# A change to a kernel

A Trainium2 kernel in raw Bass. Each change is traced through the code before it is run; then its result is given, and at the end why.

## The inputs

From the reference program:

~~~python
D_MODEL = 2048
BATCH = 1
SEQ = 256
DEPTH = 1
HEAD_DIM = 128
N_MEM = 256
GRID_W = 64
DIL_PAIRS = ((128, 1), (512, 4), (2048, 16))
A_HEADS_PER_GROUP = 2
A_HEADS = A_HEADS_PER_GROUP * len(DIL_PAIRS)
A_BLOCK = 64
B_Q_HEADS = 6
B_KV_HEADS = 2
B_QBLOCK = 128
ROPE_THETA = 10000.0
C_HEADS = 4
N_BRANCH = 3
REL_BUCKETS = 32
REL_MAX_DIST = 1024
D_FF = -(-8 * D_MODEL // (3 * 256)) * 256
EPS = 1e-6
NEG = -1e30
A_W = A_HEADS * HEAD_DIM
A_OUT_W = A_HEADS_PER_GROUP * HEAD_DIM
B_QW = B_Q_HEADS * HEAD_DIM
B_KVW = B_KV_HEADS * HEAD_DIM
C_W = C_HEADS * HEAD_DIM
IN_SPLITS = (A_W, A_W, A_W, B_QW, B_KVW, B_KVW, C_W, N_BRANCH * D_MODEL)
IN_W = sum(IN_SPLITS)
CHUNK = 64
Q_BLOCK = 2 * CHUNK
MIX_WIDTH = D_MODEL
ATTN_WIDTH = MIX_WIDTH // 2
ATTN_HEADS = 8
ATTN_HEAD_DIM = ATTN_WIDTH // ATTN_HEADS
LRU_WIDTH = MIX_WIDTH - ATTN_WIDTH
LRU_BLOCKS = 8
LRU_BLOCK_DIM = LRU_WIDTH // LRU_BLOCKS
CONV_WIDTH = 4
LRU_C = 8.0
OFF_Q = 0
OFF_K = OFF_Q + ATTN_WIDTH
N_ADA = 6
def setup_inputs(seed=0):
    out = dict(first_inputs(seed))
    for name, value in second_inputs(seed + 1).items():
        if name != "x":
            out[name + "_2"] = value
    return out
def setup_inputs(seed=0):
    import zlib
    import numpy as np
    out = dict(_drawn_inputs(seed))
    spreads = {}
    factors = {'g_mix': 3.485,
     'g_qa': 5.034,
     'g_ka': 5.51,
     'g_qb': 6.414,
     'g_kb': 6.907,
     'g_mem': 5.092,
     'g_qc': 6.806,
     'g_kc': 7.192,
     'conv_b_2': 19.491,
     'lru_b_a_2': 64.0,
     'lru_b_x_2': 64.0,
     'g_attn_out_2': 105.819,
     'g_lru_out_2': 111.903,
     'g_ffn': 5.381,
     'b_ada_2': 4.89,
     'g_mix_2': 3.933,
     'g_ffn_2': 17.398}
    for name, (base, spread) in spreads.items():
        noise = np.random.default_rng([zlib.crc32(name.encode()), seed]).standard_normal(out[name].shape)
        drawn = base * np.exp(spread * noise) if base else spread * noise
        out[name] = __import__('jax').numpy.asarray(drawn.astype(out[name].dtype))
    for name, factor in factors.items():
        out[name] = (out[name] * factor).astype(out[name].dtype)
    return out
~~~

## The kernel

This version passes the check below. Parts that the changes do not touch are left out, as marked.

~~~python
import math
import numpy as np
import concourse.bass as bass
from concourse import mybir
F32 = mybir.dt.float32
F32R = mybir.dt.float32r
U32 = mybir.dt.uint32
ALU = mybir.AluOpType
ACT = mybir.ActivationFunctionType
AX = mybir.AxisListType
P = 128
D = 2048
SEQ = 256
TOK = SEQ // P
KT = D // P
HD = 128
EPS = 1e-6
NEG = -1e30
SCALE = 1.0 / math.sqrt(HD)
# ... lines 20 to 22 left out
D_FF = 5632
FF_GROUPS = D_FF // 512
ADA = 6 * D
# ... lines 26 to 33 left out
BUCKETS, MAX_DIST = 32, 1024
# ... lines 35 to 41 left out
Q_GATES = Q_HEADS + 8
Q_BRANCH = Q_GATES + 12
Q_WO = Q_BRANCH + 3
Q_FFN = Q_WO + 4
Q_IN2 = Q_FFN + 3 * FF_GROUPS
Q_OUT2 = Q_IN2 + 10
Q_PQ = Q_OUT2 + 4
Q_PEER = Q_PQ + 4
QUADS = Q_PEER + 2 * PEER_GROUPS
C_GMEM, C_GMIX, C_GFFN, C_GMIX2, C_GFFN2 = (16 * i for i in range(5))
# ... lines 52 to 60 left out
NCOLS = C_BF + 1
FOLD_MEM, FOLD_X, FOLD_O, FOLD_M, FOLD_FFN, FOLD_MIX2, FOLD_ATT, FOLD_LRU, FOLD_PEER = 0, 4, 8, 11, 15, 19, 23, 25, 27
def program(nc, t):
    base0 = 16512
    K = 1024
    def at(name, shape, dt, off):
        return nc.alloc_sbuf_tensor_at(name, shape, dt, offset=base0 + off)
    raw = at("raw", [P, 4, 2048], F32, 0)
    hi = at("hi", [P, 4, 2048], F32R, 32 * K)
    lo = at("lo", [P, 4, 2048], F32R, 64 * K)
    XO = 96 * K
    x = at("x", [P, TOK, D], F32, XO)
    hTh = at("hTh", [P, KT, SEQ], F32R, 112 * K)
    hTl = at("hTl", [P, KT, SEQ], F32R, 128 * K)
    A = 144 * K
    memraw = at("memraw", [P, TOK, D], F32, 112 * K)
    memTh = at("memTh", [P, KT, SEQ], F32R, A)
    memTl = at("memTl", [P, KT, SEQ], F32R, A + 16 * K)
# ... lines 79 to 83 left out
    rope = at("rope", [P, 2, TOK, HD], F32, A + 43 * K)
    stage = at("stage", [P, TOK, 512], F32, A + 45 * K)
    stage2 = at("stage2", [P, TOK, 512], F32, A + 49 * K)
    fold = at("fold", [P, 2, 4, SEQ], F32, A + 45 * K)
    probs = at("probs", [P, TOK, SEQ], F32, A + 45 * K)
    probsT = at("probsT", [P, TOK, SEQ], F32, A + 49 * K)
    gst = at("gst", [P, TOK, 512], F32, A + 53 * K)
    obuf = at("obuf", [P, TOK, HEADS, HD], F32, XO)
    tabs = at("tabs", [32, 6], F32, A + 38 * K)
    oneh = at("oneh", [32, 512], F32, A + 32 * K)
    dmask = at("dmask", [6, 512], F32, A + 34 * K)
    bvec = at("bvec", [6, 512], F32, A + 36 * K)
# ... lines 96 to 102 stand in the diff
    adaraw = at("adaraw", [P, 2, 2, 1024], F32, A)
    adaacc = at("adaacc", [P, 1024], F32, A + 16 * K)
# ... lines 105 to 129 left out
    mt2 = at("mt2", [P, TOK, 512], F32, A + 8 * K)
# ... lines 131 to 155 left out
    ga2 = at("ga2", [P, D], F32, A + 40 * K)
    gfin = at("gfin", [P, D], F32, A + 16 * K)
    CO = A + 57 * K
    ident = at("ident", [P, P], F32, CO)
    anti = at("anti", [P, P], F32, CO + 512)
    ones = at("ones", [P, P], F32, CO + 1 * K)
    iota = at("iota", [P, P], F32, CO + 1 * K + 512)
    cols = at("cols", [P, NCOLS], F32, CO + 2 * K)
    gb = at("gb", [P, 2, HD], F32, CO + 3 * K)
    causal = at("causal", [P, 384], F32, CO + 4 * K)
    small_at = [CO + 5 * K + 512]
    def small(name, shape, dt=F32):
        words = int(np.prod(shape[1:]))
        h = at(name, shape, dt, small_at[0])
# ... lines 170 to 175 stand in the diff
    cs = small("cs", [P, 16])
    modT = small("modT", [P, 4, 16])
    gmod = small("gmod", [P, 16])
    lam = small("lam", [P, 4, 8])
# ... lines 180 to 188 left out
    def pair(b):
        return ps[:, b:b + 2, :]
# ... lines 191 to 194 left out
    bias_d = nc.dram_tensor("bias_scratch", [6, 512], F32, kind="Internal").ap()
    gates_d = nc.dram_tensor("gates_scratch", [12, P, TOK * 512], F32, kind="Internal").ap()
    mod_d = nc.dram_tensor("mod_scratch", [ADA], F32, kind="Internal").ap()
# ... lines 198 to 201 left out
    def sem(name):
        if name not in sems:
            sems[name] = nc.alloc_semaphore(name)
        return sems[name]
    raw_in = [sem(f"raw_in{s}") for s in range(4)]
    hi_done, lo_done, piece_used = sem("hi_done"), sem("lo_done"), sem("piece_used")
    head_quads = [0, 2, 3, 4, 5, 6, 7]
    ADA_IN = [sem("ada_in0"), sem("ada_in1")]
# ... lines 210 to 223 stand in the diff
                load(t["w_merge"], n + Q_BRANCH, n)
            with sp.Fori(0, 3 * FF_GROUPS) as n:
                load(t["w_ffn"], n + Q_FFN, n)
            with sp.Fori(0, Q_PEER - Q_IN2) as n:
                load(t["w_second"], n + Q_IN2, n)
            with sp.Fori(0, 2 * PEER_GROUPS) as n:
                load(t["w_peer"], n + Q_PEER, n)
            sp.wait_ge(sem("final"), 2)
            sp.dma_start(t["out"].rearrange("(k p) d -> p k d", p=P), x[:]).then_inc(sem("out_st"), 16)
# ... lines 233 to 244 stand in the diff
            def load_hankel(h):
                if h >= 2:
                    pool.wait_ge(sem("att_s"), h - 1)
                src = bass.AP(bias_d.tensor, h * 512, [[1, P], [1, 384]])
                pool.dma_start(hank[:, h % 2, :], src).then_inc(sem(f"hank_in{h % 2}"), 16)
            load_hankel(0)
            load_hankel(1)
            def store_gates(c):
                pool.wait_ge(sem("chunk_out"), Q_GATES + c + 1)
                pool.dma_start(gates_d[c], gst[:].rearrange("p k n -> p (k n)")).then_inc(sem("gate_st"), 16)
            for n in range(48):
                if n % 3 == 0 and n // 3 + 2 < A_HEADS:
                    load_hankel(n // 3 + 2)
# ... lines 258 to 270 stand in the diff
            def ada_piece(a, j, first):
# ... lines 272 to 293 left out
            for k, part in enumerate((0, 1, 3, 4)):
# ... lines 295 to 301 stand in the diff
            pool.wait_ge(sem("fold_lo"), FOLD_ATT)
# ... lines 303 to 305 left out
            pool.wait_ge(sem("fold_tr"), FOLD_LRU)
# ... lines 307 to 319 stand in the diff
                    rest_piece(g + (Q_PEER + 1), s)
            def load_group(g, u):
                pool.dma_start(wc[:, u], (w_d[:, bass.ds(g * 512, 512)] if not isinstance(g, int) else
# ... lines 323 to 337 left out
            with pool.Fori(EARLY, PEER_GROUPS) as g:
                pool.wait_ge(sem("pmul"), g)
# ... lines 340 to 347 stand in the diff
            def round_piece(q, s):
                act.wait_ge(raw_in[s], 16 * q + 16)
# ... lines 350 to 384 stand in the diff
                    if n == 0:
                        act.wait_ge(sem("fold_lo"), FOLD_O)
                    else:
                        act.wait_ge(sem("head_tr"), n)
                    nc.scalar.copy(stage[:], pair(2 * (q % 2))).then_inc(sem("chunk_out"), 1)
                    act.wait_ge(sem("head_ms"), n + 1)
                    nc.scalar.activation(hss[:, 1, :], hss[:, 0, :], ACT.Sqrt).then_inc(sem("head_root"), 1)
                else:
                    if q == 1:
                        act.wait_ge(sem("bias_st"), 16)
                    dst = vC[:] if q == 1 else vAB[:, :, 4 * (q - 8):4 * (q - 8) + 4, :]
                    src = pair(2 * (q % 2)).rearrange("p k (h d) -> p k h d", d=HD)
# ... lines 397 to 418 left out
            for f in range(3):
                fold_hi(FOLD_O + f, oTh, 4 * f)
# ... lines 421 to 437 stand in the diff
                    act.wait_ge(sem("fmul"), g)
                nc.scalar.activation(gact[:], pair(0), ACT.Silu).then_inc(sem("silu"), 1)
            def gate_up_down(b, j):
                round_piece(3 * b + (Q_FFN + 2 + j // 4 + 1), j % 4)
# ... lines 442 to 449 left out
            with act.Fori(0, FF_GROUPS - 1) as b:
                for j in range(12):
                    gate_up_down(b, j)
                    if j == 1:
                        ffn_hi(b)
# ... lines 455 to 466 stand in the diff
            nc.scalar.activation(lam[:, 1, :], lam[:, 0, :], ACT.Exp).then_inc(sem("lam_e"), 1)
            for c in range(10):
                q = Q_IN2 + c
                for s in range(4):
                    round_piece(q + 1, s)
                act.wait_ge(piece_used, 4 * q + 4)
                if c < 8:
                    if c >= 1:
                        act.wait_ge(sem("in_tr"), c)
                    else:
                        act.wait_ge(sem("fold_lo"), FOLD_ATT)
# ... lines 478 to 522 left out
            nc.scalar.activation(rstd[:, 0, :], ssum[:], ACT.Sqrt).then_inc(sem("ms2_root"), 1)
# ... lines 524 to 530 left out
            nc.scalar.activation(lrs[:, 0, :], lrs[:, 0, :], ACT.Sqrt).then_inc(sem("lru_root"), 1)
            for f in range(2):
                fold_hi(FOLD_LRU + f, hTh, 8 + 4 * f)
# ... lines 534 to 543 stand in the diff
                    round_piece(q + 1, s)
                act.wait_ge(piece_used, 4 * q + 4)
                if c >= 1:
                    act.wait_ge(sem("pq_tr"), c)
                else:
                    act.wait_ge(sem("fold_lo"), FOLD_PEER + 4)
                nc.scalar.copy(stage[:], pair(2 * (c % 2))).then_inc(sem("pq_out"), 1)
            def gelu(g, u, out=True):
                act.wait_ge(piece_used, 4 * g + 4 * (Q_PEER + 1))
# ... lines 553 to 609 left out
            with act.Fori(EARLY - 1, PEER_GROUPS - 1) as b:
                for j in range(8):
# ... lines 612 to 614 left out
                    if j == 3:
                        act.wait_ge(piece_used, 8 * b + (4 * Q_PEER + 8))
# ... lines 617 to 628 stand in the diff
            def step(ins):
                seq[0] += 1
                ins.then_inc(sem("dve_seq"), 1)
                dve.wait_ge(sem("dve_seq"), seq[0])
            V = nc.vector
            def rest_piece(q, s):
                dve.wait_ge(hi_done, 4 * q + (s + 1))
                if not isinstance(q, int) or q >= 1:
                    dve.wait_ge(piece_used, 4 * q + (s - 3))
                V.tensor_tensor(lo[:, s, :], raw[:, s, :], hi[:, s, :].bitcast(F32), ALU.subtract).then_inc(lo_done, 1)
            def rest_quad(q):
                for s in range(4):
                    rest_piece(q, s)
            def fold_lo(f, dst, at0):
                dve.wait_ge(sem("fold_hi"), f + 1)
                V.tensor_tensor(dst[0][:, at0:at0 + 4, :], fold[:, f % 2], dst[1][:, at0:at0 + 4, :].bitcast(F32),
                                ALU.subtract).then_inc(sem("fold_lo"), 1)
            def fold_ready(f, turned):
                if turned is not None:
                    dve.wait_ge(sem("fold_tr"), turned)
# ... lines 649 to 659 stand in the diff
                    f = f0 + g
                    turned = f + 1 if f < FOLD_LRU else f - 1
                    fold_ready(f, turned)
                    for k in range(4):
                        kt = 4 * g + k
                        col = src[:, scale_at + kt:scale_at + kt + 1]
                        if shift is None:
                            ins = V.tensor_scalar(fold[:, f % 2, k], quarters(fold_bank(f))[:, k], col, None, ALU.mult)
                        else:
                            ins = V.tensor_scalar(fold[:, f % 2, k], quarters(fold_bank(f))[:, k], col,
                                                  modT[:, shift, kt:kt + 1], ALU.mult, ALU.add)
# ... lines 671 to 684 stand in the diff
                h8 = stage[:].rearrange("p k (h d) -> p (k h) d", d=HD)
                s8 = stage2[:].rearrange("p k (h d) -> p (k h) d", d=HD)
# ... lines 687 to 714 left out
            def head_out(q):
# ... lines 716 to 719 left out
                for k in range(4):
                    src = quarters(4)[:, k]
# ... lines 722 to 725 left out
                    if h < 16:
                        scale = 1.0 if 6 <= h < 12 else SCALE
                        ins = V.tensor_scalar(qkT[:, h], src, cols[:, C_HEAD + h:C_HEAD + h + 1], scale,
                                              ALU.mult, ALU.mult)
# ... lines 730 to 738 stand in the diff
                    head_norm(q)
            for n in range(48):
                q, s = divmod(4 * Q_GATES + n, 4)
                rest_piece(q + 1, s)
                h, part = divmod(n, 3)
# ... lines 744 to 778 left out
            V.tensor_tensor(obuf[:, :, 4:6, :], obuf[:, :, 4:6, :], obuf[:, :, 0:2, :], ALU.add)\
                .then_inc(sem("o_ready"), 1)
            for f in range(FOLD_O, FOLD_M):
# ... lines 782 to 795 stand in the diff
                V.tensor_scalar(fold[:, f % 2], quarters(fold_bank(f)), 0.5, None, ALU.mult).then_inc(sem("fold_t"), 1)
                fold_lo(f, (hTl, hTh), 4 * j)
# ... lines 798 to 808 stand in the diff
                    m = 2 * j + k
                    col = cs[:, m:m + 1]
                    src = adaraw[:, j % 2, k, :]
# ... lines 812 to 820 left out
            def ada_row(a, b):
                dve.wait_ge(sem("ada_mm"), a + 1)
                dve.wait_ge(sem("bada_in"), 16 * a + 16)
                for k in range(2):
                    V.tensor_tensor(modrow[0:1, 512 * k:512 * k + 512], ps[0:1, b + k, :],
                                    modrow[0:1, 512 * k:512 * k + 512], ALU.add).then_inc(sem("modrow"), 1)
            dve.wait_ge(sem("cs_done"), 1)
            for n in range(16):
                q, s = divmod(4 * Q_WO + n, 4)
                if s == 3:
                    dve.wait_ge(sem("x_back"), 16)
                    dve.wait_ge(piece_used, 4 * q + 4)
                    c = q - Q_WO
# ... lines 834 to 845 stand in the diff
                V.tensor_tensor(fact[:], gact[:], pair(2), ALU.mult).then_inc(sem("fmul"), 1)
            def ffn_lo(b):
                dve.wait_ge(sem("ffn_hi"), b + 1)
                V.tensor_tensor(factTl[:], quarters(4), factTh[:].bitcast(F32), ALU.subtract).then_inc(sem("ffn_lo"), 1)
            def ffn_down(b, s, used):
                dve.wait_ge(piece_used, used)
                if not isinstance(b, int):
                    dve.wait_ge(sem("x_sum"), 4 * b + (s + 1))
                xc = x[:, :, 512 * s:512 * s + 512]
                V.tensor_tensor(xc, xc, pair(6 if s % 2 == 0 else 0), ALU.add).then_inc(sem("x_sum"), 1)
            dve.sem_inc(sem("x_sum"), 1)
# ... lines 857 to 872 left out
            ffn_lo(FF_GROUPS - 1)
            for j in range(4):
# ... lines 875 to 885 stand in the diff
                step(V.tensor_scalar(z2, e, 2.0, None, ALU.add))
# ... lines 887 to 905 left out
                    dve.wait_ge(sem("fold_tr"), FOLD_ATT)
# ... lines 907 to 993 left out
                ins.then_inc(sem("fold_t"), 1)
# ... lines 995 to 999 left out
            for g in range(2):
# ... lines 1001 to 1006 left out
                ins.then_inc(sem("fold_t"), 1)
# ... lines 1008 to 1010 left out
            for c in range(4):
                q = Q_OUT2 + c
                rest_quad(q + 1)
                dve.wait_ge(piece_used, 4 * q + 4)
                cut = slice(512 * c, 512 * c + 512)
# ... lines 1016 to 1025 stand in the diff
            def scores_out(c):
                dve.wait_ge(sem("psc"), c + 1)
                if c == 0:
                    dve.wait_ge(sem("fold_tr"), FOLD_PEER + 4 - 2)
# ... lines 1030 to 1167 left out
                        peer_mul(b + 1, 0, gacc[:], 16 * b + 16 * (2 - EARLY + (EARLY + 1) // 2))
            peer_lo(PEER_GROUPS - 1, 0)
# ... lines 1170 to 1184 stand in the diff
        @block.tensor
        def _(pe):
# ... lines 1187 to 1191 left out
            def wide_piece(q, s, b, th=None, tl=None):
                th, tl = (hTh, hTl) if th is None else (th, tl)
                pe.wait_ge(lo_done, 4 * q + (s + 1))
                for k in range(4):
                    for m in range(TOK):
                        ins = split_products(ps[:, b + m, :], th, tl,
                                             (slice(None), 4 * s + k, slice(P * m, P * m + P)), s,
                                             slice(512 * k, 512 * k + 512), s == 0 and k == 0, s == 3 and k == 3)
                ins.then_inc(piece_used, 1)
            def down_piece(q, s, b, th, tl):
# ... lines 1202 to 1206 left out
                ins.then_inc(piece_used, 1)
# ... lines 1208 to 1212 left out
            def fold_turn(f, tiles):
                free = f if FOLD_M <= f < FOLD_FFN else f - 1
# ... lines 1215 to 1232 stand in the diff
                if n >= 1:
                    pe.wait_ge(sem("head_T"), n)
                else:
# ... lines 1236 to 1249 stand in the diff
            heads = [(h, 6 + h, h) for h in range(6)]
            heads += [(16 + j, 22 + j // 3, 6 + j // 3) for j in range(B_HEADS)]
            heads += [(12 + j, None, j) for j in range(C_HEADS)]
            for n in range(48):
# ... lines 1254 to 1257 left out
                h, part = divmod(n, 3)
# ... lines 1259 to 1298 left out
            pe.wait_ge(sem("fold_lo"), FOLD_M)
            pe.wait_ge(sem("chunk_out"), Q_BRANCH)
            def merged_turn(j):
                pe.wait_ge(sem("merge"), j + 1)
                fold_turn(FOLD_M + j, lambda k, m: merged[:, m, P * (4 * j + k):P * (4 * j + k) + P])
            for n in range(12):
                q, s = divmod(4 * Q_BRANCH + n, 4)
# ... lines 1306 to 1312 stand in the diff
                    for m in range(TOK):
# ... lines 1314 to 1323 stand in the diff
                    ins = T.matmul(ps[0:1, b + k, :], ones[:, 0:1], adaacc[:, 512 * k:512 * k + 512],
                                   start=True, stop=True)
                ins.then_inc(sem("ada_mm"), 1)
            for n in range(16):
                q, s = divmod(4 * Q_WO + n, 4)
# ... lines 1329 to 1340 stand in the diff
            def ffn_down(b, q, s):
                if s == 0:
                    pe.wait_ge(sem("ffn_lo"), b + 1)
                if s >= 2:
                    pe.wait_ge(sem("x_sum"), 4 * b + s)
# ... lines 1346 to 1353 stand in the diff
                for j in range(12):
                    q, s = 3 * b + (Q_FFN + 2 + j // 4), j % 4
                    if j == 0:
                        pe.wait_ge(sem("silu"), b + 1)
                        pe.wait_ge(sem("x_sum"), 4 * b + 1)
# ... lines 1359 to 1371 left out
            ffn_turn(FF_GROUPS - 1)
# ... lines 1373 to 1381 stand in the diff
                    pe.wait_ge(sem("fold_t"), FOLD_ATT)
# ... lines 1383 to 1388 left out
                turn(4, lambda k, m: stage[:, m, P * k:P * k + P]).then_inc(sem("in_tr"), 1)
# ... lines 1390 to 1397 stand in the diff
                    pe.wait_ge(sem("lw_in"), 32)
# ... lines 1399 to 1464 left out
            pe.wait_ge(sem("fold_lo"), FOLD_PEER)
            for c in range(4):
                if c >= 2:
# ... lines 1468 to 1475 stand in the diff
                    pe.wait_ge(sem("out2"), 4)
                    pe.wait_ge(sem("fold_t"), FOLD_PEER + 4)
# ... lines 1478 to 1490 left out
            for c in range(4):
# ... lines 1492 to 1500 stand in the diff
                    key_scores(c - 2)
            pe.wait_ge(sem("pq_out"), 3)
            wide_piece(Q_PEER, 0, 0)
# ... lines 1504 to 1585 left out
def _tables():
# ... lines 1587 to 1594 left out
    oneh = (bucket[None, :] == np.arange(BUCKETS)[:, None]).astype(np.float32)
    dmask = np.zeros((6, 512), np.float32)
# ... lines 1597 to 1604 left out
    rope = np.stack([cos, sin]).reshape(2, TOK, P, HD).transpose(2, 0, 1, 3)
    f = np.arange(384)[None, :] - P
    causal = np.where(f <= np.arange(P)[:, None], 0.0, NEG)
    sel = np.repeat(np.eye(8, dtype=np.float32)[:, :, None], SEQ, axis=2)
    return {"ident": eye, "anti": eye[::-1], "iota": np.tile(np.arange(P, dtype=np.float32), (P, 1)),
# ... lines 1610 to 1618 left out
def kernel(**inputs):
# ... lines 1620 to 1631 left out
    merge = np.concatenate([branch, _wide(v["w_o"][0])])
# ... lines 1633 to 1648 left out
    cols = np.zeros((P, NCOLS), np.float32)
# ... lines 1650 to 1676 left out
~~~

## The check

Each version is built for the chip and then run in the instruction-level simulator with its race detector on. The run must end, and the outputs must be finite and agree with the reference within bounds. A version can fail by a data race, a semaphore race, a deadlock, NaN or inf, wrong values, a read of memory that it has not written, or a refusal by the build. The simulator fills memory that was never written with NaN and refuses most reads of bytes that still belong to an earlier tile. The race detector takes semaphore waits and drains, with what follows from them, as order. Queue order serves between TensorE's matmuls and transposes, except in the row-tile case below; on another engine it does not order a compute instruction's write after an earlier compute instruction's read, whatever the distance. It also counts as data races, when nothing orders them, two engines on one PSUM bank and 32-partition quadrant, reads included; two matmuls from different row tiles of one tiling mode into one bank and quadrant; and two Pool instructions in which different Q7 cores both read or both write the same 16 partitions, the cores being counted from each operand's start partition. A wait on an engine's compute instruction covers its earlier compute instructions. Most reads of SBUF or PSUM bytes last written under another tensor's name are refused, padding included.

## Change 1, to the kernel above

~~~diff
--- before.py
+++ after.py
@@ -96,7 +96,7 @@
     oTh = at("oTh", [P, 12, SEQ], F32R, A)
     oTl = at("oTl", [P, 12, SEQ], F32R, A + 12 * K)
     merged = at("merged", [P, TOK, D], F32, A + 24 * K)
-    gl = at("gl", [P, 3, TOK, 512], F32, XO)
+    gl = at("gl", [P, 4, TOK, 512], F32, XO)
     mt0 = at("mt0", [P, TOK, 512], F32, A + 40 * K)
     mt1 = at("mt1", [P, TOK, 512], F32, A + 53 * K)
     xn = at("xn", [P, TOK, D], F32, A + 24 * K)
@@ -170,6 +170,7 @@
         small_at[0] += -(-words * 4 // 32) * 32
         return h
     ssum = small("ssum", [P, TOK])
+    sq = small("sq", [P, TOK, 4])
     rstd = small("rstd", [P, 2, TOK])
     hss = small("hss", [P, 3, 8])
     fs = small("fs", [P, TOK, 8])
@@ -210,14 +211,24 @@
     with nc.Block() as block:
         @block.sync
         def _(sp):
-            sp.dma_start(memraw[:], t["mem"].rearrange("(k p) d -> p k d", p=P)).then_inc(sem("mem_in"), 16)
-            sp.dma_start(x[:], t["x"].rearrange("(k p) d -> p k d", p=P)).then_inc(sem("x_in"), 16)
+            sp.dma_start(ident[:], t["ident"]).then_inc(sem("ident_in"), 16)
+            for c in range(4):
+                cut = slice(512 * c, 512 * c + 512)
+                sp.dma_start(memraw[:, :, cut], t["mem"].rearrange("(k p) d -> p k d", p=P)[:, :, cut])\
+                    .then_inc(sem(f"mem_in{c // 2}"), 16)
+            sp.dma_start(cols[:], t["cols"]).then_inc(sem("cols_in"), 16)
             def load(src, q, n):
                 for s in range(4):
                     if not isinstance(q, int) or q >= 1:
                         sp.wait_ge(lo_done, 4 * q + (s - 3))
                     sp.dma_start(raw[:, s, :], src[4 * n + s]).then_inc(raw_in[s], 16)
             load(t["w_first"], 0, 0)
+            sp.dma_start(x[:], t["x"].rearrange("(k p) d -> p k d", p=P)).then_inc(sem("x_in"), 16)
+            for dst, src in ((anti, "anti"), (cs, "c"), (iota, "iota"), (causal, "causal"), (tabs, "rel_bias"),
+                             (oneh, "oneh"), (dmask, "dmask"), (rope, "rope")):
+                sp.dma_start(dst[:], t[src]).then_inc(sem("const_in"), 16)
+            sp.dma_start(gb[:, 0, :], t["g_qb"].to_broadcast([P, HD])).then_inc(sem("const_in"), 16)
+            sp.dma_start(gb[:, 1, :], t["g_kb"].to_broadcast([P, HD])).then_inc(sem("const_in"), 16)
             with sp.Fori(1, Q_BRANCH) as n:
                 load(t["w_first"], n, n)
             with sp.Fori(0, Q_FFN - Q_BRANCH) as n:
@@ -233,12 +244,14 @@
             sp.wait_ge(sem("out_st"), 16)
         @block.gpsimd
         def _(pool):
-            for dst, src in ((ident, "ident"), (anti, "anti"), (cols, "cols"), (cs, "c"), (iota, "iota"),
-                             (causal, "causal"), (tabs, "rel_bias"), (oneh, "oneh"), (dmask, "dmask"),
-                             (rope, "rope")):
-                pool.dma_start(dst[:], t[src]).then_inc(sem("const_in"), 16)
-            pool.dma_start(gb[:, 0, :], t["g_qb"].to_broadcast([P, HD])).then_inc(sem("const_in"), 16)
-            pool.dma_start(gb[:, 1, :], t["g_kb"].to_broadcast([P, HD])).then_inc(sem("const_in"), 16)
+            def rest_piece(q, s):
+                pool.wait_ge(hi_done, 4 * q + (s + 1))
+                if not isinstance(q, int) or q >= 1:
+                    pool.wait_ge(piece_used, 4 * q + (s - 3))
+                nc.gpsimd.tensor_tensor(lo[:, s, :], raw[:, s, :], hi[:, s, :].bitcast(F32), ALU.subtract)\
+                    .then_inc(lo_done, 1)
+            for s in range(4):
+                rest_piece(0, s)
             pool.wait_ge(sem("bvec"), 1)
             pool.dma_start(bias_d, bvec[:]).then_inc(sem("bias_st"), 16)
             pool.wait_ge(sem("bias_st"), 16)
@@ -258,13 +271,13 @@
                 if n % 4 == 3:
                     store_gates(n // 4)
             pool.wait_ge(sem("gate_st"), 16 * 12)
-            for j in range(4):
-                if j == 0:
-                    pool.wait_ge(sem("fold_tr"), FOLD_M)
-                else:
-                    pool.wait_ge(sem("merge"), j)
-                pool.dma_start(gl[:].rearrange("p b k n -> p b (k n)"),
-                               gates_d[j:12:4].rearrange("b p n -> p b n")).then_inc(sem("gl_in"), 16)
+            pool.wait_ge(sem("fold_tr"), FOLD_M)
+            for n in range(12):
+                j, part = divmod(n, 3)
+                if n >= 4:
+                    pool.wait_ge(sem("gated"), n - 3)
+                pool.dma_start(gl[:, n % 4].rearrange("p k n -> p (k n)"), gates_d[4 * part + j])\
+                    .then_inc(sem(f"gl_in{n % 4}"), 16)
             pool.wait_ge(sem("merge"), 4)
             pool.dma_start(x[:], t["x"].rearrange("(k p) d -> p k d", p=P)).then_inc(sem("x_back"), 16)
             pool.wait_ge(piece_used, 4 * Q_WO)
@@ -295,7 +308,7 @@
                 with nc.allow_non_contiguous_dma(reason="a column of the modulation for each partition"):
                     pool.dma_start(modT[:, k, :], mod_d[part * D:(part + 1) * D].rearrange("(k p) -> p k", p=P))\
                         .then_inc(sem("modT_in"), 16)
-            pool.wait_ge(sem("xn_done"), 2 * 4)
+            pool.wait_ge(sem("xn_done"), 8 * 4)
             pool.dma_start(x_d, x[:].rearrange("p k n -> p (k n)")).then_inc(sem("x_st"), 16)
             pool.dma_start(wf[:], t["w_f"]).then_inc(sem("wf_in"), 16)
             pool.dma_start(lwa[:], t["lru_w_a"]).then_inc(sem("lw_in"), 16)
@@ -307,13 +320,8 @@
             pool.wait_ge(sem("lru_ms"), 1)
             pool.dma_start(x[:].rearrange("p k n -> p (k n)"), x_d).then_inc(sem("x_back"), 16)
             pool.dma_start(ga1[:], bass.AP(mod_d.tensor, 2 * D, [[0, P], [1, D]])).then_inc(sem("ga1_in"), 16)
-            pool.wait_ge(sem("xn_done"), 2 * 5)
+            pool.wait_ge(sem("xn_done"), 8 * 5)
             pool.dma_start(keysT[:], t["keys"]).then_inc(sem("keys_in"), 16)
-            def rest_piece(q, s):
-                pool.wait_ge(hi_done, 4 * q + (s + 1))
-                pool.wait_ge(piece_used, 4 * q + (s - 3))
-                nc.gpsimd.tensor_tensor(lo[:, s, :], raw[:, s, :], hi[:, s, :].bitcast(F32), ALU.subtract)\
-                    .then_inc(lo_done, 1)
             pool.wait_ge(lo_done, 4 * (Q_PEER + 1))
             with pool.Fori(0, EARLY - 1) as g:
                 for s in range(4):
@@ -340,8 +348,8 @@
                 pool.dma_start(wc[:, 0], w_d[:, bass.ds(g * 512, 512)].rearrange("(k p) n -> p k n", p=P))\
                     .then_inc(sem("wc_in0"), 16)
             pool.wait_ge(sem("pmul"), PEER_GROUPS)
-            pool.dma_start(ga2[:], bass.AP(mod_d.tensor, 5 * D, [[0, P], [1, D]])).then_inc(sem("ga2_in"), 16)
-            pool.dma_start(gfin[:], t["g_final"].to_broadcast([P, D])).then_inc(sem("gfin_in"), 16)
+            pool.dma_start(ga2[:], bass.AP(mod_d.tensor, 5 * D, [[0, P], [1, D]])).then_inc(sem("tail_in"), 16)
+            pool.dma_start(gfin[:], t["g_final"].to_broadcast([P, D])).then_inc(sem("tail_in"), 16)
         @block.scalar
         def _(act):
             a_seq = [0]
@@ -350,35 +358,48 @@
                 if not isinstance(q, int) or q >= 1:
                     act.wait_ge(piece_used, 4 * q + (s - 3))
                 nc.scalar.copy(hi[:, s, :], raw[:, s, :]).then_inc(hi_done, 1)
-            def norm(u, src):
+            def squares(u, c, src):
+                for k in range(TOK):
+                    n = 8 * u + 2 * c + k
+                    if n >= 2:
+                        act.wait_ge(sem("sq_done"), n - 1)
+                    nc.scalar.activation(gst[:, k], src[:, k, 512 * c:512 * c + 512], ACT.Square,
+                                         accum_out=sq[:, k, c:c + 1]).then_inc(sem("sq_done"), 1)
+            def norm(u, src, f0, dst_t, between=lambda g: None):
                 dst = src if u < 2 else xn
-                for k in range(TOK):
-                    nc.scalar.activation(fold[:].rearrange("p a b n -> p (a b n)"), src[:, k, :], ACT.Square,
-                                         accum_out=ssum[:, k:k + 1]).then_inc(sem("sq_done"), 1)
-                    act.wait_ge(sem("sq_done"), 2 * u + k + 1)
                 act.wait_ge(sem("ms_done"), u + 1)
                 nc.scalar.activation(rstd[:, 0, :], ssum[:], ACT.Sqrt).then_inc(sem("root_done"), 1)
                 act.wait_ge(sem("rstd_done"), u + 1)
-                for k in range(TOK):
-                    nc.scalar.activation(dst[:, k, :], src[:, k, :], ACT.Copy, scale=rstd[:, 1, k:k + 1])\
-                        .then_inc(sem("xn_done"), 1)
+                def scaled(c):
+                    for k in range(TOK):
+                        cut = slice(512 * c, 512 * c + 512)
+                        nc.scalar.activation(dst[:, k, cut], src[:, k, cut], ACT.Copy, scale=rstd[:, 1, k:k + 1])\
+                            .then_inc(sem("xn_done"), 1)
+                scaled(0)
+                scaled(1)
+                for g in range(4):
+                    fold_hi(f0 + g, dst_t, 4 * g)
+                    between(g)
+                    if g < 2:
+                        scaled(g + 2)
             def fold_hi(f, dst, at0):
                 act.wait_ge(sem("fold_t"), f + 1)
                 nc.scalar.copy(dst[:, at0:at0 + 4, :], fold[:, f % 2]).then_inc(sem("fold_hi"), 1)
-            act.wait_ge(sem("mem_in"), 16)
-            norm(0, memraw)
-            for f in range(4):
-                fold_hi(FOLD_MEM + f, memTh, 4 * f)
-            for s in range(4):
-                round_piece(0, s)
+            for c in range(4):
+                act.wait_ge(sem(f"mem_in{c // 2}"), 32)
+                squares(0, c, memraw)
+            norm(0, memraw, FOLD_MEM, memTh, lambda g: round_piece(0, g))
             act.wait_ge(sem("x_in"), 16)
-            act.wait_ge(sem("fold_lo"), FOLD_X)
-            norm(1, x)
-            for f in range(4):
-                fold_hi(FOLD_X + f, hTh, 4 * f)
+            for c in range(4):
+                squares(1, c, x)
+            for s in range(2):
+                round_piece(1, s)
+            act.wait_ge(sem("fold_tr"), FOLD_X)
+            norm(1, x, FOLD_X, hTh, lambda g: round_piece(1, 2 + g) if g < 2 else None)
             for q in range(Q_GATES):
-                for s in range(4):
-                    round_piece(q + 1, s)
+                if q >= 1:
+                    for s in range(4):
+                        round_piece(q + 1, s)
                 act.wait_ge(piece_used, 4 * q + 4)
                 if q in head_quads:
                     n = head_quads.index(q)
@@ -421,17 +442,20 @@
             for n in range(12):
                 q, s = divmod(4 * Q_BRANCH + n, 4)
                 round_piece(q + 1, s)
-                if n % 3 == 2 and n >= 5:
+                if n % 3 == 1 and n >= 4:
                     fold_hi(FOLD_M + n // 3 - 1, hTh, 4 * (n // 3 - 1))
-            fold_hi(FOLD_M + 3, hTh, 12)
             nc.scalar.activation(cs[:], cs[:], ACT.Silu).then_inc(sem("cs_done"), 1)
             for n in range(16):
                 q, s = divmod(4 * Q_WO + n, 4)
                 round_piece(q + 1, s)
-            act.wait_ge(sem("x_ready"), 1)
-            norm(2, x)
-            for f in range(4):
-                fold_hi(FOLD_FFN + f, hTh, 4 * f)
+                if n == 0:
+                    fold_hi(FOLD_M + 3, hTh, 12)
+                if n % 4 == 1 and n >= 4:
+                    act.wait_ge(sem("wo_out"), n // 4)
+                    squares(2, n // 4 - 1, x)
+            act.wait_ge(sem("wo_out"), 4)
+            squares(2, 3, x)
+            norm(2, x, FOLD_FFN, hTh)
             def silu(g):
                 act.wait_ge(piece_used, 4 * Q_FFN + 4 if isinstance(g, int) else 12 * g + 4 * Q_FFN)
                 if not isinstance(g, int):
@@ -455,12 +479,13 @@
                     if j == 3:
                         silu(b + 1)
             ffn_hi(FF_GROUPS - 1)
-            for j in range(4):
-                round_piece(Q_IN2, j)
-            act.wait_ge(sem("x_ready"), 2)
-            norm(3, x)
-            for f in range(4):
-                fold_hi(FOLD_MIX2 + f, hTh, 4 * f)
+            for j in range(5):
+                if j < 4:
+                    round_piece(Q_IN2, j)
+                if j >= 1:
+                    act.wait_ge(sem("x_sum"), 4 * (FF_GROUPS - 1) + j + 1)
+                    squares(3, j - 1, x)
+            norm(3, x, FOLD_MIX2, hTh)
             act.wait_ge(sem("wf_in"), 16)
             nc.scalar.copy(wfh[:], wf[:]).then_inc(sem("wfh"), 1)
             act.wait_ge(sem("lam_n"), 1)
@@ -534,10 +559,12 @@
             for c in range(4):
                 for s in range(4):
                     round_piece(Q_OUT2 + c + 1, s)
-            act.wait_ge(sem("x_ready"), 3)
-            norm(4, x)
-            for f in range(4):
-                fold_hi(FOLD_PEER + f, hTh, 4 * f)
+                    if s == 1 and c >= 1:
+                        act.wait_ge(sem("out2_sum"), c)
+                        squares(4, c - 1, x)
+            act.wait_ge(sem("out2_sum"), 4)
+            squares(4, 3, x)
+            norm(4, x, FOLD_PEER, hTh)
             for c in range(4):
                 q = Q_PQ + c
                 for s in range(4):
@@ -617,12 +644,12 @@
                         act.wait_ge(sem("pmul"), b + 1)
                         nc.scalar.activation(gacc[:], pair(0), ACT.Gelu_apprx_tanh).then_inc(sem("gelu"), 1)
             peer_hi(PEER_GROUPS - 1, 0)
-            act.wait_ge(sem("x_ready"), 4)
+            act.wait_ge(sem("x_ready"), 1)
             for k in range(TOK):
                 nc.scalar.activation(y[:, k, :], x[:, k, :], ACT.Square, accum_out=ssum[:, k:k + 1])\
-                    .then_inc(sem("ssq3"), 1)
-            act.wait_ge(sem("ms3"), 1)
-            nc.scalar.activation(rstd[:, 0, :], ssum[:], ACT.Sqrt).then_inc(sem("ms3_root"), 1)
+                    .then_inc(sem("sq_done"), 1)
+            act.wait_ge(sem("ms_done"), 6)
+            nc.scalar.activation(rstd[:, 0, :], ssum[:], ACT.Sqrt).then_inc(sem("root_done"), 1)
         @block.vector
         def _(dve):
             seq = [0]
@@ -649,11 +676,13 @@
                 if f >= 2:
                     dve.wait_ge(sem("fold_hi"), f - 1)
                     dve.wait_ge(sem("fold_lo"), f - 1)
-            def norm(u, f0, scale_at, shift, scale_tile=None):
-                dve.wait_ge(sem("sq_done"), 2 * u + 2)
+            def stats(u):
+                dve.wait_ge(sem("sq_done"), 8 * u + 8)
+                step(V.tensor_reduce(ssum[:], sq[:], AX.X, ALU.add))
                 V.tensor_scalar(ssum[:], ssum[:], 1.0 / D, EPS, ALU.mult, ALU.add).then_inc(sem("ms_done"), 1)
                 dve.wait_ge(sem("root_done"), u + 1)
                 V.reciprocal(rstd[:, 1, :], rstd[:, 0, :]).then_inc(sem("rstd_done"), 1)
+            def folds(u, f0, scale_at, shift, scale_tile=None, between=lambda g: None):
                 src = cols if scale_tile is None else scale_tile
                 th, tl = (memTh, memTl) if u == 0 else (hTh, hTl)
                 for g in range(4):
@@ -671,14 +700,20 @@
                     ins.then_inc(sem("fold_t"), 1)
                     if g >= 1:
                         fold_lo(f - 1, (tl, th), 4 * g - 4)
+                        between(g - 1)
                 fold_lo(f0 + 3, (tl, th), 12)
-            V.memset(ones[:], 1.0).then_inc(sem("ones"), 1)
+                between(3)
+            step(V.memset(ones[:], 1.0))
+            stats(0)
+            dve.wait_ge(sem("cols_in"), 16)
+            folds(0, FOLD_MEM, C_GMEM, None)
+            stats(1)
+            dve.wait_ge(sem("const_in"), 16 * 10)
             dve.wait_ge(sem("bias_mm"), 1)
             V.tensor_tensor(bvec[:], ps[0:6, 7, :], dmask[:], ALU.add).then_inc(sem("bvec"), 1)
-            dve.wait_ge(sem("const_in"), 16 * 12)
-            norm(0, FOLD_MEM, C_GMEM, None)
-            rest_quad(0)
-            norm(1, FOLD_X, C_GMIX, None)
+            rest_piece(1, 0)
+            rest_piece(1, 1)
+            folds(1, FOLD_X, C_GMIX, None, between=lambda g: rest_piece(1, 2 + g) if g < 2 else None)
             def head_norm(q):
                 n = head_quads.index(q)
                 dve.wait_ge(sem("chunk_out"), q + 1)
@@ -730,9 +765,9 @@
                     else:
                         ins = V.tensor_scalar(qkT[:, h], src, SCALE if h < 22 else 1.0, None, ALU.mult)
                 ins.then_inc(sem("head_T"), 1)
-            dve.wait_ge(sem("const_in"), 16 * 12)
             for q in range(Q_GATES):
-                rest_quad(q + 1)
+                if q >= 1:
+                    rest_quad(q + 1)
                 if q - 1 in head_quads:
                     head_out(q - 1)
                 if q in head_quads:
@@ -782,14 +817,20 @@
                 fold_ready(f, f + 1)
                 V.tensor_copy(fold[:, f % 2], quarters(fold_bank(f))).then_inc(sem("fold_t"), 1)
                 fold_lo(f, (oTl, oTh), 4 * (f - FOLD_O))
-            def merge(j):
-                dve.wait_ge(sem("gl_in"), 16 * (j + 1))
-                dve.wait_ge(piece_used, 4 * Q_BRANCH + 3 * j + 3)
-                V.scalar_tensor_tensor(mt0[:], gl[:, 0], 1.0, pair(0), ALU.add, ALU.mult)
-                step(V.scalar_tensor_tensor(mt1[:], gl[:, 1], 1.0, pair(2), ALU.add, ALU.mult))
-                step(V.tensor_tensor(mt0[:], mt0[:], mt1[:], ALU.add))
-                step(V.scalar_tensor_tensor(mt1[:], gl[:, 2], 1.0, pair(6), ALU.add, ALU.mult))
-                V.tensor_tensor(merged[:, :, 512 * j:512 * j + 512], mt0[:], mt1[:], ALU.add).then_inc(sem("merge"), 1)
+            def merge(j, part):
+                n = 3 * j + part
+                dve.wait_ge(sem(f"gl_in{n % 4}"), 16 * (n // 4 + 1))
+                dve.wait_ge(piece_used, 4 * Q_BRANCH + n + 1)
+                to, banks = (mt0, mt1, mt1)[part], (0, 2, 6)[part]
+                V.scalar_tensor_tensor(to[:], gl[:, n % 4], 1.0, pair(banks), ALU.add, ALU.mult)\
+                    .then_inc(sem("gated"), 1)
+                dve.wait_ge(sem("gated"), n + 1)
+                if part == 1:
+                    step(V.tensor_tensor(mt0[:], mt0[:], mt1[:], ALU.add))
+                if part == 2:
+                    V.tensor_tensor(merged[:, :, 512 * j:512 * j + 512], mt0[:], mt1[:], ALU.add)\
+                        .then_inc(sem("merge"), 1)
+                    dve.wait_ge(sem("merge"), j + 1)
             def fold_merged(j):
                 f = FOLD_M + j
                 fold_ready(f, f + 1)
@@ -798,11 +839,9 @@
             for n in range(12):
                 q, s = divmod(4 * Q_BRANCH + n, 4)
                 rest_piece(q + 1, s)
-                if n % 3 == 2:
-                    merge(n // 3)
-                    if n >= 5:
-                        fold_merged(n // 3 - 1)
-            fold_merged(3)
+                merge(n // 3, n % 3)
+                if n % 3 == 1 and n >= 4:
+                    fold_merged(n // 3 - 1)
             def ada_piece(a, j, first):
                 dve.wait_ge(ADA_IN[j % 2], 64 * a + 16 * (j // 2 + 1))
                 for k in range(2):
@@ -834,12 +873,13 @@
                     xc = x[:, :, 512 * c:512 * c + 512]
                     V.tensor_tensor(xc, xc, pair(2 * (c % 2)), ALU.add).then_inc(sem("wo_out"), 1)
                 rest_piece(q + 1, s)
+                if n == 0:
+                    fold_merged(3)
                 ada_piece(n // 8, n % 8, n < 8)
                 if n % 8 == 7:
                     ada_row(n // 8, 6)
-            dve.wait_ge(sem("wo_out"), 4)
-            dve.sem_inc(sem("x_ready"), 1)
-            norm(2, FOLD_FFN, C_GFFN, None)
+            stats(2)
+            folds(2, FOLD_FFN, C_GFFN, None)
             def ffn_mul(g):
                 dve.wait_ge(sem("silu"), g + 1)
                 dve.wait_ge(piece_used, 4 * Q_FFN + 8 if isinstance(g, int) and g == 0 else 12 * g + (4 * Q_FFN + 4))
@@ -875,11 +915,10 @@
                 dve.wait_ge(sem("x_sum"), 4 * (FF_GROUPS - 1) + j + 1)
                 ffn_down(FF_GROUPS - 1, j, 4 * Q_IN2 - 3 + j)
                 rest_piece(Q_IN2, j)
-            dve.wait_ge(sem("x_sum"), 4 * FF_GROUPS + 1)
-            dve.sem_inc(sem("x_ready"), 1)
+            stats(3)
             dve.wait_ge(sem("modT_in"), 64)
             step(V.scalar_tensor_tensor(gmod[:], modT[:, 1, :], 1.0, cols[:, C_GMIX2:C_GMIX2 + 16], ALU.add, ALU.mult))
-            norm(3, FOLD_MIX2, 0, 0, gmod)
+            folds(3, FOLD_MIX2, 0, 0, gmod)
             dve.wait_ge(sem("wfh"), 1)
             V.tensor_tensor(wfl[:], wf[:], wfh[:].bitcast(F32), ALU.subtract).then_inc(sem("wfl"), 1)
             def log1p(out, e, z, z2):
@@ -1016,10 +1055,11 @@
                 gain = ga1[:, cut].rearrange("p (o n) -> p o n", o=1).to_broadcast([P, TOK, 512])
                 V.tensor_tensor(mt2[:], pair(2 * (c % 2)), gain, ALU.mult).then_inc(sem("out2"), 1)
                 dve.wait_ge(sem("out2"), c + 1)
-                step(V.tensor_tensor(x[:, :, cut], x[:, :, cut], mt2[:], ALU.add))
-            dve.sem_inc(sem("x_ready"), 1)
+                V.tensor_tensor(x[:, :, cut], x[:, :, cut], mt2[:], ALU.add).then_inc(sem("out2_sum"), 1)
+                dve.wait_ge(sem("out2_sum"), c + 1)
             step(V.scalar_tensor_tensor(gmod[:], modT[:, 3, :], 1.0, cols[:, C_GFFN2:C_GFFN2 + 16], ALU.add, ALU.mult))
-            norm(4, FOLD_PEER, 0, 2, gmod)
+            stats(4)
+            folds(4, FOLD_PEER, 0, 2, gmod)
             def pq_turned(c):
                 dve.wait_ge(sem("pq_tr"), c + 1)
                 V.tensor_copy(pqT[:, 4 * c:4 * c + 4, :], quarters(4)).then_inc(sem("pq_T"), 1)
@@ -1170,15 +1210,15 @@
             for j in range(4):
                 peer_down(PEER_GROUPS - 1, j, 4 * QUADS - 3 + j)
             dve.wait_ge(sem("y_sum"), 4 * PEER_GROUPS + 2)
-            dve.wait_ge(sem("ga2_in"), 16)
+            dve.wait_ge(sem("tail_in"), 32)
             step(V.tensor_tensor(y[:], y[:], ga2[:].rearrange("p (o n) -> p o n", o=1).to_broadcast([P, TOK, D]),
                                  ALU.mult))
             V.tensor_tensor(x[:], x[:], y[:], ALU.add).then_inc(sem("x_ready"), 1)
-            dve.wait_ge(sem("ssq3"), 2)
-            V.tensor_scalar(ssum[:], ssum[:], 1.0 / D, EPS, ALU.mult, ALU.add).then_inc(sem("ms3"), 1)
-            dve.wait_ge(sem("ms3_root"), 1)
+            dve.wait_ge(sem("sq_done"), 8 * 5 + 2)
+            V.tensor_scalar(ssum[:], ssum[:], 1.0 / D, EPS, ALU.mult, ALU.add).then_inc(sem("ms_done"), 1)
+            dve.wait_ge(sem("root_done"), 6)
             step(V.reciprocal(rstd[:, 1, :], rstd[:, 0, :]))
-            dve.wait_ge(sem("gfin_in"), 16)
+            dve.wait_ge(sem("tail_in"), 32)
             for k in range(TOK):
                 V.scalar_tensor_tensor(x[:, k, :], x[:, k, :], rstd[:, 1, k:k + 1], gfin[:], ALU.mult, ALU.mult)\
                     .then_inc(sem("final"), 1)
@@ -1215,18 +1255,30 @@
                 if free >= 1:
                     pe.wait_ge(sem("fold_t"), free)
                 turn(fold_bank(f), tiles).then_inc(sem("fold_tr"), 1)
-            def norm_turns(f0, src, u):
-                pe.wait_ge(sem("xn_done"), 2 * u + 2)
-                for g in range(4):
-                    fold_turn(f0 + g, lambda k, m: src[:, m, P * (4 * g + k):P * (4 * g + k) + P])
-            pe.wait_ge(sem("const_in"), 16 * 12)
+            def norm_turn(f0, g, src, u):
+                pe.wait_ge(sem("xn_done"), 8 * u + 2 * g + 2)
+                fold_turn(f0 + g, lambda k, m: src[:, m, P * (4 * g + k):P * (4 * g + k) + P])
+            def normed_quad(f0, src, u, q, b, th=None, tl=None):
+                for g in range(3):
+                    norm_turn(f0, g, src, u)
+                for s in range(4):
+                    pe.wait_ge(sem("fold_lo"), f0 + s + 1)
+                    wide_piece(q, s, b, th, tl)
+                    if s == 0:
+                        norm_turn(f0, 3, src, u)
+            pe.wait_ge(sem("ident_in"), 16)
+            normed_quad(FOLD_MEM, memraw, 0, 0, 0, memTh, memTl)
+            pe.wait_ge(sem("const_in"), 16 * 10)
+            pe.wait_ge(sem("fold_t"), FOLD_X)
             T.matmul(ps[0:6, 7, :], tabs[:], oneh[:], start=True, stop=True).then_inc(sem("bias_mm"), 1)
-            norm_turns(FOLD_MEM, memraw, 0)
-            pe.wait_ge(sem("fold_lo"), FOLD_X)
-            for s in range(4):
-                wide_piece(0, s, 0, memTh, memTl)
+            wide_piece(1, 0, 2, memTh, memTl)
             pe.wait_ge(sem("bvec"), 1)
-            norm_turns(FOLD_X, x, 1)
+            for g in range(3):
+                norm_turn(FOLD_X, g, x, 1)
+            wide_piece(1, 1, 2, memTh, memTl)
+            norm_turn(FOLD_X, 3, x, 1)
+            for s in (2, 3):
+                wide_piece(1, s, 2, memTh, memTl)
             def head_turn(q):
                 n = head_quads.index(q)
                 pe.wait_ge(sem("head_n"), n + 1)
@@ -1236,14 +1288,11 @@
                     pe.wait_ge(sem("fold_t"), FOLD_O)
                 turn(4, lambda k, m: stage[:, m, HD * k:HD * k + HD]).then_inc(sem("head_tr"), 1)
             for q in range(1, Q_GATES):
-                if q == 2:
-                    pe.wait_ge(sem("fold_lo"), FOLD_O)
                 if q >= 2:
+                    if q == 2:
+                        pe.wait_ge(sem("fold_lo"), FOLD_O)
                     pe.wait_ge(sem("chunk_out"), q - 1)
-                for s in range(4):
-                    if q == 1:
-                        wide_piece(q, s, 2, memTh, memTl)
-                    else:
+                    for s in range(4):
                         wide_piece(q, s, 2 * (q % 2))
                 if q - 1 in head_quads:
                     head_turn(q - 1)
@@ -1306,7 +1355,9 @@
                 j, part = divmod(n, 3)
                 pe.wait_ge(lo_done, 4 * q + s + 1)
                 if part == 0 and j >= 1:
-                    pe.wait_ge(sem("merge"), j)
+                    pe.wait_ge(sem("gated"), 3 * j - 1)
+                if part == 2 and j >= 1:
+                    pe.wait_ge(sem("gated"), 3 * j)
                 for k in range(4):
                     kt = 4 * part + k
                     b = 0 if kt < 2 else 2 if kt < 8 else 6
@@ -1314,10 +1365,9 @@
                         ins = split_products(ps[:, b + m, :], oTh, oTl, (slice(None), kt, slice(P * m, P * m + P)), s,
                                              slice(512 * k, 512 * k + 512), kt in (0, 2, 8), kt in (1, 7, 11))
                 ins.then_inc(piece_used, 1)
-                if part == 2 and j >= 1:
+                if part == 1 and j >= 1:
                     merged_turn(j - 1)
-            merged_turn(3)
-            pe.wait_ge(sem("fold_lo"), FOLD_FFN)
+            pe.wait_ge(sem("gated"), 12)
             def ada_sum(a, b):
                 pe.wait_ge(sem("ada_sum"), 16 * a + 16)
                 for k in range(2):
@@ -1329,12 +1379,13 @@
                 c = q - Q_WO
                 if s == 0 and c >= 2:
                     pe.wait_ge(sem("wo_out"), c - 1)
+                if c == 0:
+                    pe.wait_ge(sem("fold_lo"), FOLD_M + s + 1)
                 wide_piece(q, s, 2 * (c % 2))
+                if n == 0:
+                    merged_turn(3)
                 if n % 8 == 7:
                     ada_sum(n // 8, 6)
-            norm_turns(FOLD_FFN, xn, 2)
-            pe.wait_ge(sem("wo_out"), 4)
-            pe.wait_ge(sem("fold_lo"), FOLD_MIX2)
             def ffn_turn(b):
                 pe.wait_ge(sem("fmul"), b + 1)
                 turn(4, lambda k, m: fact[:, m, P * k:P * k + P]).then_inc(sem("ffn_tr"), 1)
@@ -1346,8 +1397,7 @@
                 elif s == 0 and not isinstance(b, int):
                     pe.wait_ge(sem("x_sum"), 4 * b + 1)
                 down_piece(q, s, 6 if s % 2 == 0 else 0, factTh, factTl)
-            for s in range(4):
-                wide_piece(Q_FFN, s, 0)
+            normed_quad(FOLD_FFN, xn, 2, Q_FFN, 0)
             for s in range(4):
                 wide_piece(Q_FFN + 1, s, 2)
             with pe.Fori(0, FF_GROUPS - 1) as b:
@@ -1373,9 +1423,6 @@
             pe.wait_ge(sem("x_sum"), 4 * (FF_GROUPS - 1) + 1)
             for s in range(4):
                 ffn_down(FF_GROUPS - 1, Q_IN2 - 1, s)
-            norm_turns(FOLD_MIX2, xn, 3)
-            pe.wait_ge(sem("x_sum"), 4 * FF_GROUPS + 1)
-            pe.wait_ge(sem("fold_lo"), FOLD_ATT)
             def in_turn(c):
                 pe.wait_ge(sem("in_out"), c + 1)
                 if c == 0:
@@ -1390,8 +1437,11 @@
             for c in range(10):
                 if c >= 2:
                     pe.wait_ge(sem("in_out"), c - 1)
-                for s in range(4):
-                    wide_piece(Q_IN2 + c, s, 2 * (c % 2))
+                if c == 0:
+                    normed_quad(FOLD_MIX2, xn, 3, Q_IN2, 0)
+                else:
+                    for s in range(4):
+                        wide_piece(Q_IN2 + c, s, 2 * (c % 2))
                 if 1 <= c <= 8:
                     in_turn(c - 1)
                 if c == 4:
@@ -1468,8 +1518,6 @@
                     pe.wait_ge(sem("out2"), c - 1)
                 for s in range(4):
                     wide_piece(Q_OUT2 + c, s, 2 * (c % 2))
-            norm_turns(FOLD_PEER, xn, 4)
-            pe.wait_ge(sem("fold_lo"), FOLD_PEER + 4)
             def pq_turn(c):
                 pe.wait_ge(sem("pq_out"), c + 1)
                 if c == 0:
@@ -1492,9 +1540,10 @@
                 if c >= 2:
                     pe.wait_ge(sem("pq_out"), c - 1)
                 if c == 0:
-                    pe.wait_ge(sem("out2"), 4)
-                for s in range(4):
-                    wide_piece(Q_PQ + c, s, 2 * (c % 2))
+                    normed_quad(FOLD_PEER, xn, 4, Q_PQ, 0)
+                else:
+                    for s in range(4):
+                        wide_piece(Q_PQ + c, s, 2 * (c % 2))
                 if c >= 1:
                     pq_turn(c - 1)
                 if c >= 2:
~~~

### Trace

**Step 1, inventory in diff order.**
- `gl` grows from three to four 4 KiB slots at XO. `sq` adds 32 bytes to the small area.
- SP takes over the constants. `ident_in`, `mem_in0/1` and `cols_in` are new, and `const_in` now totals 10 DMAs.
- Pool does `rest_piece(0, s)`. Gates load as 12 pieces over `gl_in0..3`, throttled by `gated`. The `xn_done` thresholds become 8 per norm, and `tail_in` joins two DMAs.
- ACT: `squares` writes `gst` and `sq`. `norm` interleaves scaling, `fold_hi` and rounding, and squares start during WO, the last down pass and OUT2.
- DVE: `norm` splits into `stats` and `folds`, `merge` splits by part, `x_ready` shrinks to one, and `out2_sum` is new.
- PE: `normed_quad` replaces `norm_turns`, and quad 1 moves ahead. Merge waits use `gated`, and `merged_turn` moves to part 1.

**Step 2, space.** `gl` takes 4*2*512*4 = 16384 bytes, 96K to 112K, ending where `hTh` begins. It replaces `obuf` bytes, and Pool waits `fold_tr` >= FOLD_M = 11, which is every obuf turn. The small area starts at 16512 + 211456 = 227968, leaving 1408 bytes to 229376. The printed smalls sum to 32+32+32+96+64+64+256+64+128 = 768. Lines 180 to 188 are left out, so the total cannot be formed; growth is 32 bytes.

**Step 3, constants.** SP issues eight plus two DMAs on `const_in`, 160 in all; PE and DVE wait 16*10. `cols` has its own wait before `folds(0)`. `ident` is awaited by PE before its first transpose. ACT's late Silu of `cs` follows `fold_t` values that DVE issued after its `const_in` wait. The two DMAs on `mem_in0` are awaited only at the full 32, so partial completions cannot mislead. The transfers now on SP show F32 destinations and no transpose or accumulate. The sources' dtypes are not printed.

**Step 4, startup by hand.** ACT squares mem, sq_done reaching 8. DVE reduces `sq` [P,2,4] to `ssum` [P,2] inside `step`, then raises ms_done 1. ACT scales columns 0 and 1, so xn_done is 4, and PE turns 0 and 1 run. DVE fold 0 gives fold_t 1; ACT does `fold_hi(0)`, rounds (0,0), then `scaled(2)` makes xn_done 6, so turn 2 runs. DVE fold 1 and `fold_lo(0)` follow; Pool gives lo_done 1; PE does `wide_piece(0,0)`. Turn 3 needs xn_done 8, raised after `fold_hi(1)` from fold_t 2, already issued. DVE's fold 3 needs fold_tr 4, coming after a wide piece that needs only fold_lo 1. No cycle appears.

**Step 5, two producers of lo_done.** Could DVE's fifth increment precede Pool's fourth? DVE waits `bias_mm` first. PE issues that matmul after `wide_piece(0,3)`, which waited lo_done 4. The increments are therefore ordered.

**Step 6, quad 1 and the x norm.** PE's bias matmul uses bank 7 after fold_t 4, so all four mem folds have been read. The next turns wait `bvec`, closing DVE's read of bank 7. `wide_piece(1,0)` needs lo_done 5, from DVE after `stats(1)`; ACT has rounded (1,0) and (1,1) before `norm(1)`. `between(0)` and `between(1)` on DVE need hi_done 7 and 8, which ACT supplies after fold_hi of f=4 and f=5. Both need only fold_t 5 and 6, already raised. Turn f=7 follows `wide_piece(1,1)` at lo_done 6. `hTh` overlies `memraw`; ACT's `wait_ge(sem("fold_tr"), FOLD_X)` covers the last memraw read. The q=0 and q=1 loop bodies skip exactly the work already done.

**Step 7, `squares` hazards.** `gst[:, k]` is rewritten every second instruction, and `wait_ge(sq_done, n - 1)` covers instruction n-2. For norm 1, n=8 waits 7. `sq` is rewritten only after ms_done of the previous norm, raised after the stepped reduce. `ssum` and `rstd` reuse passes through root_done; root_done u+1 also covers earlier scaled reads on ACT. The first gate write to `gst` follows ms_done 2. Before squares(2), wo_out 1 descends from gl_in, hence gate_st, and from the last `mt1` read at the same bytes. During squares(3) and squares(4), tenants of A+53K in lines 105 to 155 are partly left out; the printed ones do not clash.

**Step 8, merge.** PE part 0 writes banks 0 and 2, part 1 bank 2, part 2 bank 6, each with its pair. For j=1, part 0 waits gated 2, covering the reads of pairs 0 and 2; part 2 waits gated 3, covering pair 6. j=3 gives 8 and 9. DVE reads pair 0 while PE writes 2, which are different banks. `mt1` at part 2 is rewritten after the stepped add; `mt0` at the next j follows the `merge` wait. Pool piece 4 waits gated 1 and piece 11 waits 8, freeing slots 0 and 3. DVE piece 11 waits `gl_in3` at 48, its third use. `gates_d[4 * part + j]` picks the same chunks as the old stride.

**Step 9, merged folds and WO.** At n=4 PE turns merged 0 after merge 1; DVE and ACT fold it at n=4. Turn 3 falls after WO piece 0, which needs only FOLD_M+1. DVE's first WO rest needs ACT's round, and that needs this piece; then `fold_merged(3)` meets the turn. Pieces 1, 2 and 3 wait FOLD_M+2, +3 and +4. No cycle. `gated` 12 frees banks 0, 2 and 6 for WO and `ada_sum`. ACT at n=5 waits wo_out 1, which DVE gives at n=3, independent of later rounding.

**Step 10, later norms.** For FFN, turns use xn_done 18, descending from wo_out 4 and from DVE after `ada_row`, so bank 6 is free. For MIX2, ACT waits x_sum 42 to 45; the initial increment plus 40 earlier sums makes the last group's sums exactly these. Rounds 2 and 3 need x_sum 42 and 43, which DVE raises before needing them. For PEER, out2_sum 1 to 4 precede squares; ACT at c=1, s=1 waits a sum whose quad was rounded already. The removed bank waits are all implied by xn_done.

**Step 11, tail and removed signals.** sq_done 42 is 40 + 2; ms_done and root_done reach 6. `tail_in` is awaited at 32. Pool's 8*4 and 8*5 match the scaled counts. Removed `ones`, `ms3`, `ssq3` and the higher `x_ready` counts have no printed waiter left; omitted lines cannot be judged.

**Step 12, weighing.** No printed line yields a fault. The riskiest new access is `gst` as scratch while the last down pass still runs. Its ordering is by `sq_done` and `x_sum`, though neighbouring layouts are partly unseen. Next is `hTh` over `memraw`, closed by the `fold_tr` wait. The forecast is a pass.

Verdict before the run: it passes the check (chance of passing: 77 in 100).

### Result

The version passed the check.

## Why change 1 passed

A near version deadlocked:

~~~text
DeadlockException: Deadlock detected!
simulate(): machine quiescent with 41 timeline(s) still parked — deadlock:
  core 0 I-13924: parked on SemWait { wait: SyncWait { sync_type: semaphore, id: 105, ant_name: Some("lo_done"), wait_mode: sem_ge_reg, wait_value: None, wait_reg: Some("SP_tmp_191") }, receive_overhead_ns: 0 }
  core 0 I-2529: parked on SemWait { wait: SyncWait { sync_type: semaphore, id: 104, ant_name: Some("hi_done"), wait_mode: sem_ge_imm, wait_value: Some(5), wait_reg: None }, receive_overhead_ns: 11 }
[cut]
~~~

From that version to this one:

~~~diff
--- before.py
+++ after.py
@@ -393,6 +393,8 @@
             for c in range(4):
                 squares(1, c, x)
+            for s in range(2):
+                round_piece(1, s)
             act.wait_ge(sem("fold_tr"), FOLD_X)
-            norm(1, x, FOLD_X, hTh, lambda g: round_piece(1, g))
+            norm(1, x, FOLD_X, hTh, lambda g: round_piece(1, 2 + g) if g < 2 else None)
             for q in range(Q_GATES):
                 if q >= 1:
@@ -712,5 +714,5 @@
             rest_piece(1, 0)
             rest_piece(1, 1)
-            folds(1, FOLD_X, C_GMIX, None, between=lambda g: rest_piece(1 + g // 2, (2 + g) % 4) if g < 2 else None)
+            folds(1, FOLD_X, C_GMIX, None, between=lambda g: rest_piece(1, 2 + g) if g < 2 else None)
             def head_norm(q):
                 n = head_quads.index(q)
~~~

The risky spot is the start of the x norm. After `stats(1)`, DVE runs `rest_piece(1, 0)` before `folds(1, FOLD_X, ...)`, and that piece waits `hi_done` >= 4*1+1 = 5. `hi_done` 5 comes from ACT's `round_piece(1, 0)`. In this version ACT issues it in `for s in range(2): round_piece(1, s)` ahead of `norm(1, ...)`; its own waits need only the load of quad 1 and `piece_used` 1 and 2, which PE raises in quad 0.

The near version had no such loop and rounded (1, 0) through `lambda g: round_piece(1, g)`. There ACT first meets `fold_hi(FOLD_X)`, which waits `fold_t` >= 5. DVE raises that only inside `folds(1)`, behind its park on `hi_done`. The message shows I-2529 parked on `hi_done` with `wait_value: Some(5)`, which fits exactly. I-13924, on `lo_done` with an SP register, is likely SP's loading loop starved as a consequence.

The pieces inside the folds also match: `between(0)` and `between(1)` need `hi_done` 7 and 8, supplied after `fold_hi` of folds 4 and 5, whose `fold_t` is already raised. The deciding rule, in-order waits forming a cycle, comes from the code and the message.

On a chip. No chip run of this version is shown, and a pass in the simulator leaves that open.

The trace in hindsight. The forecast was right. Step 6 decided it: it noted that ACT "has rounded (1,0) and (1,1) before `norm(1)`" and matched `hi_done` 7 and 8 to the later rounds. It did not spell out the cycle that this order prevents. Steps 2 and 7 left doubts on unprinted lines, the small-area total and the tenants near `gst`; the pass settles both for the checker. Step 3's unprinted source dtypes are settled likewise. Step 11's omitted waiters on removed semaphores caused no hang.

To carry over. When rounding and rest pieces are interleaved with folds on two engines, write both engines' orders side by side and check that every piece awaited before the folds is produced before the partner's first wait on a fold.
